# A change to a kernel

A Trainium2 kernel in raw Bass. Each change is traced through the code before it is run; then its result is given, and at the end why.

## The inputs

From the reference program:

~~~python
D_MODEL = 1024
BATCH = 1
SEQ = 1024
DEPTH = 2
SSM_WIDTH = D_MODEL // 2
SSM_GROUP = 16
SSM_GROUPS = SSM_WIDTH // SSM_GROUP
SSM_STATE = 64
DT_MIN = 1e-3
DT_MAX = 1e-1
N_HEADS = 8
QK_NOPE = 64
QK_ROPE = 32
QK_DIM = QK_NOPE + QK_ROPE
V_DIM = 64
Q_LORA = 256
KV_LORA = 128
ROPE_BASE = 10000.0
Q_BLOCK = 128
D_FF = -(-8 * D_MODEL // (3 * 256)) * 256
N_MOD = 6
EPS = 1e-6
IN_SIZES = (SSM_WIDTH, Q_LORA, KV_LORA, QK_ROPE, D_MODEL, D_MODEL)
IN_COLS = SSM_WIDTH + Q_LORA + KV_LORA + QK_ROPE + 2 * D_MODEL
kernel_name = "hybrid_s5_mla_adaln_trunk"
~~~

The reference program's inputs, by name, type and shape:

~~~text
x: float32 [1, 1024, 1024]
c: float32 [1, 1024]
positions: int32 [1, 1024]
w_ada: float32 [2, 1024, 6144]
b_ada: float32 [2, 6144]
norm1_g: float32 [2, 1024]
w_in: float32 [2, 1024, 2976]
ssm_a_re: float32 [2, 32, 64]
ssm_a_im: float32 [2, 32, 64]
ssm_log_dt: float32 [2, 32]
ssm_b_re: float32 [2, 32, 64, 16]
ssm_b_im: float32 [2, 32, 64, 16]
ssm_c_re: float32 [2, 32, 16, 64]
ssm_c_im: float32 [2, 32, 16, 64]
ssm_d: float32 [2, 512]
w_glu: float32 [2, 512, 512]
b_glu: float32 [2, 512]
w_a_out: float32 [2, 512, 1024]
q_norm_g: float32 [2, 256]
w_uq: float32 [2, 256, 768]
kv_norm_g: float32 [2, 128]
w_uk: float32 [2, 128, 512]
w_uv: float32 [2, 128, 512]
w_b_out: float32 [2, 512, 1024]
w_out: float32 [2, 1024, 1024]
norm2_g: float32 [2, 1024]
w_gate: float32 [2, 1024, 2816]
w_up: float32 [2, 1024, 2816]
w_down: float32 [2, 2816, 1024]
final_g: float32 [1024]
~~~

## The kernel

This version passes the check below. Parts that the changes do not touch are left out, as marked.

~~~python
from contextlib import ExitStack
import math
import numpy as np
import concourse.bass as bass
from concourse import mybir
from concourse.alu_op_type import AluOpType as ALU
ACT = mybir.ActivationFunctionType
F32 = mybir.dt.float32
F32R = mybir.dt.float32r
BF16 = mybir.dt.bfloat16
I32 = mybir.dt.int32
P = 128
# ... lines 13 to 21 left out
SSM_GROUP, SSM_STATE = 16, 64
# ... lines 23 to 27 left out
    def __init__(self, sem, per_layer, before=0):
        self.sem, self.per_layer, self.before = sem, per_layer, before
# ... lines 30 to 48 left out
def column_rows(c, b_ada, norm1_g, norm2_g, b_glu, q_norm_g, kv_norm_g, final_g):
    rows = np.zeros((P, b_ada.shape[0], ROWS), np.float32)
    for first, v in ((ROW_B_ADA, b_ada), (ROW_N1, norm1_g), (ROW_N2, norm2_g), (ROW_BGLU, b_glu), (ROW_QN, q_norm_g),
                     (ROW_KVN, kv_norm_g), (ROW_C, c), (ROW_FG, final_g[None])):
        n = v.shape[1] // P
        rows[:, :, first:first + n] = v.reshape(v.shape[0], n, P).transpose(2, 0, 1)
    return rows
# ... lines 56 to 67 left out
def trunk(nc, x, c, positions, pos_q, row_consts, state_space, rope_const, w_ada, w_in, w_glu, w_a_out, w_uq, w_uk, w_uv,
# ... lines 69 to 72 left out
    TT = SEQ // P
    HALF = SEQ // 2
    SSM = w_glu.shape[1]
    G, N_STATE, M = SSM // SSM_GROUP, SSM_STATE, SSM_GROUP
# ... lines 77 to 80 left out
    PAIRS = HEADS // 2
    FT = w_gate.shape[2] // P
    SPLIT = (0, SSM, SSM + Q_LORA, SSM + Q_LORA + KV_LORA, SSM + Q_LORA + KV_LORA + QK_ROPE)
    assert (D, SEQ, SSM, G, N_STATE, M, Q_LORA, KV_LORA, HEADS) == (1024, 1024, 512, 32, 64, 16, 256, 128, 8)
    assert CH * M == P and FT % 2 == 0
# ... lines 86 to 90 left out
    Y_ORDER = (0, 2, 1, 3)
# ... lines 92 to 112 left out
    u_dram = nc.dram_tensor("u_scratch", (G, M, CH, NC), F32, kind="Internal").ap()
    y_dram = nc.dram_tensor("y_scratch", (G, M, CH, NC), F32, kind="Internal").ap()
# ... lines 115 to 119 left out
    with ctx:
# ... lines 121 to 155 left out
        s5p = sb("s5p", [P, 4 * G * M + 4 * G])
        b_st, b_sw, c_st, c_sw = (s5p[:, n * G * M:(n + 1) * G * M].rearrange("p (g m) -> p g m", m=M) for n in range(4))
        a_t = s5p[:, 4 * G * M:4 * G * M + 2 * G].rearrange("p (i g) -> p i g", i=2)
        d_t, ldt = (s5p[:, 4 * G * M + n * G:4 * G * M + (n + 1) * G] for n in (2, 3))
# ... lines 160 to 208 left out
        o_un = sb("o_un", [P, SEQ])
# ... lines 210 to 217 left out
        c_n = sb("c_n", [P, G, M])
# ... lines 219 to 224 left out
        toe = sb("toe", [P, 2, CH, M, 4])
# ... lines 226 to 231 left out
        toe_col = sb("toe_col", [P, M, 4])
        assert where[0] <= zero + 148 * K
        where[0] = tables_at
        m_1 = sb("m_1", [P, 2, 4, CH, M])
        be = sb("be", [P, 2, 4, CH, M])
        m_tmp = sb("m_tmp", [P, 2, 4, CH, M])
# ... lines 238 to 240 left out
        d_col = sb("d_col", [P, G, M])
        toe_g = sb("toe_g", [P, 4, CH, M])
        assert where[0] <= tables_at + 24 * K
        place(8)
        yt = sb("yt", [P, 4, SEQ])
        y_lo_a = sb("y_lo_a", [P, 2, SEQ], F32R)
        place(32)
        y_hi = sb("y_hi", [P, 4, SEQ], F32R)
        glu_s = sb("glu_s", [P, 2, SEQ])
        place(140)
        y_lo_b = sb("y_lo_b", [P, 2, SEQ], F32R)
# ... lines 252 to 316 left out
        ps = ctx.enter_context(nc.psum_tensor("ps", [P, 8, 512], F32))
# ... lines 318 to 320 left out
        def count(name, per_layer, before=0, credit=0):
            counter = Count(ctx.enter_context(nc.semaphore(name)), per_layer, before + credit)
            if credit:
                credits.append((counter, credit))
            return counter
# ... lines 326 to 338 left out
        rows_loaded = [count(f"rows{n}_loaded", 0) for n in range(4)]
# ... lines 340 to 397 left out
        pt_hi_done = count("pt_hi_done", 32 * PAIRS)
        pt_ready = [count("pt0_ready", 16 * PAIRS, credit=1),
                    count("pt1_ready", 16 * PAIRS, credit=1)]
        pv_mm = count("pv_mm", 8 * PAIRS, credit=1)
        o_part = count("o_part", 4 * PAIRS)
        o_sum = count("o_sum", 4 * PAIRS)
        o_norm = count("o_norm", 2 * PAIRS)
        o_hi_done = count("o_hi_done", 2 * PAIRS)
        o_ready = count("o_ready", 2 * PAIRS)
        s5_loaded = count("s5_loaded", 16)
        s5_pe = count("s5_pe", 8, -1, credit=2)
        s5_dve = count("s5_dve", S5_DVE_STEPS)
        s5_act = count("s5_act", 3)
        mat_step = count("mat_step", 6 * 8, credit=1)
        ut_loaded = [count("ut0_loaded", 64 * 4), count("ut1_loaded", 64 * 4)]
        s5_tr = count("s5_tr", 8)
        s5_tr_ev = count("s5_tr_ev", 8)
        toe_col_mm = count("toe_col_mm", 8)
        toe_col_done = count("toe_col_done", 8)
        toe_loaded = count("toe_loaded", 16 * CH * 8)
        toe_ready = count("toe_ready", 8)
        v_mm = count("v_mm", 8)
# ... lines 420 to 426 stand in the diff
        yg_hi_done = count("yg_hi_done", 4)
        yg_ready = count("yg_ready", 4)
        gl_loaded = count("gl_loaded", 32 * KT)
        mg_free = count("mg_free", KT, credit=2)
        mg_step = count("mg_step", 2 * KT)
        mg_hi_done = count("mg_hi_done", KT)
        mg_ready = count("mg_ready", KT)
        x_back = [count("x_back_first", 16), count("x_back_rest", 16)]
        wo_ev = count("wo_ev", KT + 2, credit=2)
        blocks_loaded = [count(f"block{s}_loaded", 16 * LAST) if s not in (0, 6) else
                         count(f"block{s}_loaded", 16 * FT) for s in (0, 1, 2, 3, 6, 7)]
        blocks_loaded[4:4] = (None, None)
        block_sum = count("block_sum", 4 * (LAST - 1))
        block_hi = count("block_hi", 9 * LAST - 1)
        block_lo = count("block_lo", 9 * LAST - 1)
        slot_used = [count("slot0_used", 2 * LAST + 1), count("slot1_used", 2 * LAST),
                     count("slot2_used", 3 * LAST + 1), count("slot3_used", 2 * (LAST - 1), credit=1)]
        tail_used = count("tail_used", 2)
        e1_sum = count("e1_sum", 4)
        e_sum = count("e_sum", 12)
        e_hi = count("e_hi", 16)
        e1_ready = count("e1_ready", 4)
# ... lines 449 to 459 left out
        def wait(eng, counter, l, n):
            if counter.at(l, n) > 0:
                eng.wait_ge(counter.sem, counter.at(l, n))
        def apart(eng):
            eng.sem_inc(waited.sem, 1)
# ... lines 465 to 516 left out
        def block_lo_part(pool, l, f, name, i=0):
            s, r = block_slot(f, name), RAW_SLOT[name]
            pool.wait_ge(block_hi.sem, block_hi.at(l, block_number(f, name) + 1) + 18 * i)
            pool.tensor_tensor(block_view(wlo, s), blocks[:, r, :], block_view(whi, s).bitcast(F32), ALU.subtract)\
# ... lines 521 to 526 left out
        def tail_lo_part(pool, l, name):
# ... lines 528 to 530 left out
            pool.tensor_tensor(e3_hi[:, j, :], blocks[:, r, :], e1_hi[:, j, :].bitcast(F32), ALU.subtract)\
# ... lines 532 to 544 left out
        def split_lo(pool, l, n, q=0, pieces=PLAIN):
            s = n % 2
            pool.wait_ge(w_hi_done.sem, w_hi_done.at(l, n + 1) + 2 * q)
            for dst, src in pieces:
                last = pool.tensor_tensor(dst(wlo[:, s, :]), src(raw[:, s, :]), dst(whi[:, s, :].bitcast(F32)),
                                          ALU.subtract)
# ... lines 551 to 561 left out
            for o, (_, x_l) in zip(outs, xs):
                pe.matmul(o, w_h, x_l, start=False, stop=False)
            return [pe.matmul(o, w_l, x_h, start=False, stop=last) for o, (x_h, _) in zip(outs, xs)]
        def halves(hi, lo, k):
            return [(hi[:, k, t * HALF:(t + 1) * HALF], lo[:, k, t * HALF:(t + 1) * HALF]) for t in range(2)]
        S5_LAG = (6,) * DEPTH
        S5_ORDER = (4, 5, 0, 1, 2, 3, 6, 7)
        def first_group(b):
            return 4 * S5_ORDER[b]
        STEPS = 2 * TT * PAIRS
        U_ORDER = ((2, 0), (2, 1), (0, 0), (0, 1), (1, 0), (1, 1), (3, 0), (3, 1))
        U_BANK = ((2, 3), (4, 5), (0, 1), (7, 6))
        U_TILES = (1, 3, 2, 0)
        U_FIRST = 4
        H_ORDER = [(0, k) for k in range(5)] + [(1, k) for k in range(5)] + [(t, k) for k in range(5, KT) for t in range(2)]
        def rb_bank(l, o):
            return (5, 4 if l == DEPTH else 5, 4, 5)[o]
        def t_tile(o, k):
            if o == 2:
                return t_low[:, k, :] if k < 4 else t_up[:, k - 4, :]
            if o == 3:
                return t_late[:, (k + 4) % 8, :]
# ... lines 584 to 590 stand in the diff
            if step < 0 or step >= STEPS:
                return None
            if g < 6:
                if i == 0:
                    return (None, (VS, 0, 1), (KO, 0, 0), (KO, 0, 1), None, None)[g]
                return ((QO, i, 0), (QO, i, 1), (VS, i, 0), (VS, i, 1), None, None)[g]
            if 9 <= g <= 13 and i + 1 < PAIRS:
                return ((QE, i + 1, 0), (QE, i + 1, 1), (KE, i + 1, 0), None, (KE, i + 1, 1))[g - 9]
            return None
        def pair_sides(i):
            return 8 * i + (2 if i else 0)
        def odd_keys(i, part):
            if i % 2:
                return (kb_hi, kb_lo)[part][:, :]
            return (k_hi, k_lo)[part][:, 1, :]
        def head_keys(i, head, part):
            return odd_keys(i, part) if head else (k_hi, k_lo)[part][:, 0, :]
        def side_number(kind, i, t):
            return pair_sides(i) + {QE: 0, KE: 2, QO: 4, VS: 6, KO: 8}[kind] + t
        def query_number(kind, i, t):
            return 4 * i + (2 if kind == QO else 0) + t
        def key_number(kind, i, t):
# ... lines 613 to 615 left out
        def half_cols(t):
            return slice(t * HALF, (t + 1) * HALF)
        def tile_products(pe, s, bank, hi, lo, kts, n_cols=P, col=0, first=True, last=True):
            kts = list(kts)
            view_h = whi[:, s, :].rearrange("p (k n) -> p k n", n=n_cols)
            view_l = wlo[:, s, :].rearrange("p (k n) -> p k n", n=n_cols)
            for wk, xk in kts:
                end = products(pe, [ps[:, bank, :], ps[:, bank + 1, :]], view_h[:, wk, col:col + P],
                               view_l[:, wk, col:col + P], halves(hi, lo, xk),
                               first and wk == kts[0][0], last and wk == kts[-1][0])
# ... lines 626 to 631 left out
        def _(sp):
# ... lines 633 to 648 left out
            for l in range(DEPTH):
# ... lines 650 to 653 left out
                def tile_unit(n, w, col, kts=KT):
                    src = w[:, col].rearrange("(k p) n -> p k n", p=P)
                    dst = raw[:, n % 2, 0:kts * P].rearrange("p (k n) -> p k n", k=kts)
                    h = kts // 2
                    return [(dst[:, 0:h, :], src[:, 0:h, :]), (dst[:, h:kts, :], src[:, h:kts, :])]
# ... lines 659 to 752 left out
                def scales_back(i, head):
# ... lines 754 to 756 left out
                    if i:
                        wait(sp, o_norm, l, n - 1)
# ... lines 759 to 767 left out
                for i in range(PAIRS):
# ... lines 769 to 774 left out
                    else:
# ... lines 776 to 782 left out
                        for j in range(CH):
                            sp.dma_start(yt[:, :, j * NC:(j + 1) * NC],
# ... lines 785 to 800 left out
                def down_unit(n, rows, d):
                    src = w_down[l][rows, d * 4 * P:(d + 1) * 4 * P].rearrange("(k p) n -> k p n", p=P)
# ... lines 803 to 821 left out
                def load_block(name, f, i=0):
                    tile = f + 2 * i
                    r = RAW_SLOT[name]
                    if name[:2] == "DN":
                        rows = bass.ds((tile - 1 + name.endswith("END")) * P, P)
                        src = w_down[l][rows, HALF * int(name[2]):HALF * (int(name[2]) + 1)]
# ... lines 828 to 893 left out
            for t in range(2):
                for k in range(KT):
                    sp.wait_ge(fin_t.sem, KT * t + k + 1)
                    sp.dma_start(out[k * P:(k + 1) * P, half_cols(t)], fin[:, k, half_cols(t)]).then_inc(out_done.sem, 16)
            sp.wait_ge(out_done.sem, 32 * KT)
        @block.gpsimd
        def _(pool):
# ... lines 901 to 904 left out
            def add_squares(l, occ, t, k):
# ... lines 906 to 910 left out
                total = sq_sum[:, half_cols(t)]
                pool.tensor_tensor(total, sq_ring[:, 2 * t, :] if k == 1 else total, sq_ring[:, 2 * t + k % 2, :],
                                   ALU.add).then_inc(sq_added[t].sem, 1)
            for l in range(DEPTH):
                def matrices(b):
# ... lines 916 to 918 left out
                    def by_powers(v, powers):
                        return v[:, grp, powers].unsqueeze(3).broadcast_to([P, 4, CH, M])
                    def by_channels(v):
                        return v[:, grp, :].unsqueeze(2).broadcast_to([P, 4, CH, M])
# ... lines 923 to 934 left out
                    def outputs():
                        wait(pool, s5_pe, l, b)
                        combine(m_1[:, j], nre, c_st, im, c_sw, slice(0, CH), ALU.subtract)
# ... lines 938 to 952 left out
                for n in range(ahead + 16, U_KR + 1):
                    column_lo(n)
                split_lo(pool, l, U_HEAD, 0, HEAD)
                split_lo(pool, l, U_HEAD + 1, 0, HEAD)
                wait(pool, w_lo_done, l, U_HEAD + 2)
                def rotary_lo(head):
                    wait(pool, kr_hi_done, l, head + 1)
                    low, high = (head_keys(head - 1, 1, part)[64:P, :] for part in (1, 0))
                    pool.tensor_tensor(low, kr_t[64:P, 0, :], high.bitcast(F32), ALU.subtract).then_inc(kr_ready[1].sem, 1)
                def query_lo(kind, i, t):
                    n = query_number(kind, i, t)
                    head = 1 if kind == QO else 0
                    wait(pool, q_hi_done, l, n + 1)
                    pool.tensor_tensor(q_lo[:, head, half_cols(t)], q_f[:, half_cols(t)],
                                       q_hi[:, head, half_cols(t)].bitcast(F32), ALU.subtract).then_inc(q_ready.sem, 1)
                def head_norm(i, head):
                    rows, n = slice(64 * head, 64 * head + 64), 2 * i + head
                    wait(pool, inv_loaded, l, 16 * (n + 1))
                    wait(pool, o_sum, l, 4 * i + 2 * head + 2)
                    pool.tensor_tensor(o_un[rows, :], o_un[rows, :], inv_bc[rows, :], ALU.mult).then_inc(o_norm.sem, 1)
                def head_lo(i, head):
                    rows, n = slice(64 * head, 64 * head + 64), 2 * i + head
# ... lines 975 to 980 stand in the diff
                    for t in range(2):
                        query_lo(QO, i, t)
                    if i == 0:
                        wait(pool, q_ready, l, 4)
                        for n in (1, 2):
                            rotary_lo(n)
                        wait(pool, kr_ready[1], l, 2)
                    if i:
                        head_lo(i - 1, 0)
                    for u in range(2):
                        if i + 1 < PAIRS:
                            split_lo(pool, l, U_HEAD + 2 * (i + 1) + u, 0, HEAD)
                        else:
                            split_lo(pool, l, U_GLU + u)
                    if i:
                        unit_ready(pool, l, U_HEAD + 2 * i + 3)
                        apart(pool)
                        head_norm(i - 1, 1)
                        wait(pool, o_norm, l, 2 * i)
                        apart(pool)
                    if i + 1 < PAIRS:
                        for t in range(2):
# ... lines 1003 to 1014 stand in the diff
                split_lo(pool, l, U_MERGE)
                wait(pool, w_lo_done, l, U_MERGE + 1)
                apart(pool)
                head_norm(PAIRS - 1, 1)
                head_lo(PAIRS - 1, 1)
                wait(pool, o_ready, l, 2 * PAIRS)
                apart(pool)
                for n in range(1, KT):
                    split_lo(pool, l, U_MERGE + n)
                split_lo(pool, l, U_OUT)
                split_lo(pool, l, U_OUT + 1)
                for n in range(KT - 2):
                    split_lo(pool, l, U_OUT + n + 2)
                    if n:
                        for t in range(2):
                            add_squares(l, 1, t, n)
                add_squares(l, 1, 0, KT - 2)
                add_squares(l, 1, 0, KT - 1)
                split_lo(pool, l, U_FFN)
                add_squares(l, 1, 1, KT - 2)
                add_squares(l, 1, 1, KT - 1)
                def e_lo_part(m, j):
                    wait(pool, e_hi, l, 3 * j + m + 3)
                    value, hi, lo = ((t_late[:, j, :], e2_hi[:, j, :], e2_lo[:, j, :]),
                                     (t_late[:, 4 + j, :], e3_hi[:, j, :], e3_lo[:, j, :]),
                                     (t_low[:, j, :], h_hi[:, j, half_cols(1)], h_lo[:, j, half_cols(1)]))[m - 2]
                    pool.tensor_tensor(lo, value, hi.bitcast(F32), ALU.subtract).then_inc(e_ready.sem, 1)
# ... lines 1042 to 1071 left out
        def _(pe):
# ... lines 1073 to 1105 left out
            for l in range(DEPTH):
# ... lines 1107 to 1145 left out
                def batch_states(b):
# ... lines 1147 to 1155 left out
                    for g in range(4):
                        last = pe.matmul(ps[:, 6, g * M:(g + 1) * M], be[:, j, g, :, :].rearrange("p j m -> p (j m)"),
# ... lines 1158 to 1246 left out
                def scores(step):
# ... lines 1248 to 1260 left out
                    for t in range(2):
                        kk = half_cols(t)
                        first = pe.matmul(ps[:, b + t, :], q_hi[:, head, q], head_keys(i, head, 0)[:, kk], start=True, stop=False)
                        if g == 6:
                            first.then_inc(unit_used.sem, 1)
                        pe.matmul(ps[:, b + t, :], q_hi[:, head, q], head_keys(i, head, 1)[:, kk], start=False, stop=False)
                        last = pe.matmul(ps[:, b + t, :], q_lo[:, head, q], head_keys(i, head, 0)[:, kk], start=False, stop=True)
                    last.then_inc(s_mm.sem, 1)
                def transposes(T):
                    wait(pe, p_exp, l, T + 1)
                    if T == 0:
                        wait(pe, side_out, l, 7)
                    for t in range(2):
                        if T:
                            wait(pe, pt_ready[t], l, T)
                        for k in range(4):
                            kt = 4 * t + k
                            last = pe.transpose(ps[:, 4 + t, k * P:(k + 1) * P], probs[:, T % 2, kt * P:(kt + 1) * P],
                                                ident[:, 0:P])
                        last.then_inc(pt_mm.sem, 1)
                def outputs(n, part):
                    i, m = divmod(n // 2, 4)
                    head = m // 2
# ... lines 1284 to 1294 stand in the diff
                        last = pe.matmul(out_, v_both, pt_lo[:, n % 2, k, :], start=False, stop=(k == TT - 1))
                    if part:
                        last.then_inc(pv_mm.sem, 1)
                wait(pe, lat_rb_ready, l, 2)
                wait(pe, lat_ready, l, 3)
                for t in range(2):
                    queries(QE, 0, t, t)
                for t in range(2):
                    keys(0, t, 2 + t)
                queries(QO, 0, 0, 4)
                queries(QO, 0, 1, 5)
                wait(pe, kr_done, l, 2)
                values(0, 0, 6)
                for step in range(STEPS + 4):
                    if 2 <= step < STEPS + 2:
                        transposes(step - 2)
                    if step < STEPS:
                        scores(step)
                    if step >= 4:
                        outputs((step - 4) // 2, step % 2)
                    side = side_of(step)
                    if side:
                        kind, i, t = side
                        wait(pe, side_out, l, side_number(*side))
                        if kind in (QE, QO):
                            queries(kind, i, t, 7)
                        elif kind == VS:
                            values(i, t, 7)
                        else:
                            keys(i, t, 7)
                def glu_products(a, nn, k):
                    return tile_products(pe, a, 4 * a + 2 * nn, y_hi[:, k - k % 2:k - k % 2 + 2, :], (y_lo_a, y_lo_b)[k // 2],
                                         [(k, k % 2)], first=(k == 0), last=(k == Y_ORDER[-1]), n_cols=2 * P, col=nn * P)
                for a in range(2):
# ... lines 1329 to 1335 stand in the diff
                            for k in kts:
                                end = glu_products(a, nn, k)
                            if kts[-1] == Y_ORDER[-1]:
                                end[1].then_inc((glu_mm, unit_used)[nn].sem, 1)
                for t in range(KT):
                    j = t % 2
                    unit_ready(pe, l, U_MERGE + t)
                    wait(pe, mg_free, l, t - 1)
                    if t == 0:
                        wait(pe, glu_sig, l, 2)
                    for k in range(PAIRS):
                        if t == 0:
                            wait(pe, o_ready, l, 2 * (k + 1))
                        tile_products(pe, j, 4 * j + 2, o_hi, o_lo, [(4 + k, k)], first=(k == 0), last=(k == PAIRS - 1))
                    for k in range(4):
                        if t == 0:
                            wait(pe, yg_ready, l, k + 1)
                        end = tile_products(pe, j, 4 * j, yg_hi, yg_lo, [(k, k)], first=(k == 0), last=(k == 3))
                    end[1].then_inc(unit_used.sem, 1)
                for n in range(KT - 2):
                    unit_ready(pe, l, U_OUT + n)
                    wait(pe, wo_ev, l, n - 1)
# ... lines 1358 to 1377 left out
                first_half, second_half = half_cols(0), half_cols(1)
# ... lines 1379 to 1398 left out
                def down_tiles(f, i, banks, tiles):
                    side = (f - 1) % 2
                    for d in tiles:
# ... lines 1402 to 1409 left out
                        end = products(pe, [ps[:, b, :], ps[:, b + 1, :]], block_view(whi, s, d % 4),
                                       block_view(wlo, s, d % 4),
                                       [(hid_hi[side][:, half_cols(t)], hid_lo[side][:, half_cols(t)]) for t in range(2)],
# ... lines 1413 to 1440 left out
                def plain_part(name, t):
# ... lines 1442 to 1445 left out
                    for j in range(4):
                        w_h, w_l, cols_ = block_view(whi, s, j), block_view(wlo, s, j), half_cols(t)
                        pe.matmul(bank, w_h, h_hi[:, k + j, cols_], start=k + j == 0, stop=False)
                        pe.matmul(bank, w_h, h_lo[:, k + j, cols_], start=False, stop=False)
                        end = pe.matmul(bank, w_l, h_hi[:, k + j, cols_], start=False, stop=k + j == KT - 1)
# ... lines 1451 to 1466 left out
                def tail_products(half, d, part):
                    j, hid = TAIL_PLACE[f"DN{d // 4}" + ("", "_END")[part]], 1 - LAST % 2 if part == 0 else LAST % 2
                    cols_ = slice((d % 4) * P, (d % 4 + 1) * P)
                    end = products(pe, [ps[:, TAIL_BANK[half][d], :]], e1_hi[:, j, cols_], e3_hi[:, j, cols_],
                                   [(hid_hi[hid][:, half_cols(half)], hid_lo[hid][:, half_cols(half)])],
# ... lines 1472 to 1580 left out
        def _(act):
            def copy(dst, src):
                return act.activation(dst, src, ACT.Copy)
# ... lines 1584 to 1588 left out
            def square(l, occ, t, k, tile=None):
                wait(act, sq_added[t], l, (KT - 1) * occ + (max(k - 2, 1) if k >= 2 else 0))
                act.activation(sq_ring[:, 2 * t + k % 2, :], x_sb[:, k if tile is None else tile, half_cols(t)], ACT.Square)\
# ... lines 1592 to 1597 left out
            def norm_rows(l, o):
                wait(act, rb_mm, l, o + 1)
                copy(rb[:, half_cols(o)], ps[:, rb_bank(l, o), :]).then_inc(rb_ready.sem, 1)
            def hidden_hi(l, o, k):
                n = h_number(o, k)
                wait(act, t_ready, l, n + 1)
                act.activation(h_hi[:, k, half_cols(o % 2)], t_tile(o, k), ACT.Identity,
# ... lines 1605 to 1632 left out
            for l in range(DEPTH):
# ... lines 1634 to 1652 left out
                for n, (ct, side) in enumerate(U_ORDER):
# ... lines 1654 to 1660 left out
                    copy(u_t[:, ct, half_cols(side)], ps[:, U_BANK[ct][side], :]).then_inc(z_act.sem, 1)
# ... lines 1662 to 1666 left out
                def batch_transposed(b):
                    wait(act, s5_tr, l, b + 1)
                    copy(mt[:, b % 2, :, :], ps[:, 4, :].rearrange("p (g n) -> p g n", g=4)).then_inc(s5_tr_ev.sem, 1)
                def batch_toeplitz(b):
                    wait(act, toe_col_done, l, b + 1)
                    for r in range(CH):
                        act.dma_start(toe[0:P - r * M, b % 2, r, :, :], toe_col[r * M:P, :, :]).then_inc(toe_loaded.sem, 16)
                def batch_by_group(b):
                    wait(act, toe_loaded, l, 16 * CH * (b + 1))
                    copy(toe_g[:, :, :, :], toe[:, b % 2, :, :, :].rearrange("p r m g -> p g r m")).then_inc(toe_ready.sem, 1)
# ... lines 1677 to 1710 left out
                def latent(n):
                    a = LATENT_ORDER[n]
                    wait(act, unit_used, l, U_CKV + n + 1)
                    copy(lat[a][:, :], pair(LATENT_BANK[n]))
# ... lines 1715 to 1720 left out
                def latent_scale(side):
                    wait(act, lat_rb_mm, l, side + 1)
                    copy(lat_rb[side][:, :], pair(2 * side)).then_inc(lat_rb_ready.sem, 1)
                def latent_hi(n):
                    wait(act, lat_t, l, n + 1)
                    copy(latn_hi[:, LATENT_ORDER[n], :], lat[LATENT_ORDER[n]][:, :]).then_inc(lat_hi_done.sem, 1)
# ... lines 1727 to 1747 left out
                split_hi(act, l, U_HEAD + 1, 0, HEAD)
                def rotary_key(head):
                    wait(act, kr_done, l, 3)
                    high = head_keys(head - 1, 1, 0) if head else k_hi[:, 0, :]
                    copy(high[64:P, :], kr_t[64:P, 0, :]).then_inc(kr_hi_done.sem, 1)
                def query_hi(kind, i, t):
                    head = 1 if kind == QO else 0
                    wait(act, side_out, l, side_number(kind, i, t) + 1)
                    copy(q_hi[:, head, half_cols(t)], q_f[:, half_cols(t)]).then_inc(q_hi_done.sem, 1)
                def key_hi(kind, i, t, bank):
                    head = 1 if kind == KO else 0
                    wait(act, side_mm, l, side_number(KE if i else kind, i, t) + 1)
                    copy(head_keys(i, head, 0)[0:64, half_cols(t)], ps[64 * head:64 * head + 64, bank, :])\
                        .then_inc(k_hi_done.sem, 1)
                def value_hi(i, t, bank):
                    wait(act, side_mm, l, side_number(VS, i, t) + 1)
                    copy(v_st[:, 4 * t:4 * t + 4, 0::3, :], ps[:, bank, :].rearrange("p (k a n) -> p k a n", k=4, a=2))\
                        .then_inc(v_hi_done.sem, 1)
                def head_part(M):
                    i, m = divmod(M, 4)
                    head = m // 2
                    rows, rest = (slice(64 * h, 64 * h + 64) for h in (head, 1 - head))
# ... lines 1770 to 1776 stand in the diff
                    copy(o_hi[rows, i, :], o_un[rows, :]).then_inc(o_hi_done.sem, 1)
                for t in range(2):
                    query_hi(QE, 0, t)
                for t in range(2):
                    key_hi(KE, 0, t, 2 + t)
                rotary_key(0)
                table(ACT.Exp)
                for t in range(2):
                    query_hi(QO, 0, t)
                value_hi(0, 0, 6)
                for side in y_stored:
                    wait(act, side, l, 64 * 4)
                for step in range(STEPS + 5):
                    i, g = divmod(step, 2 * TT)
                    if step >= 8 and step % 4 == 0:
                        head_part((step - 8) // 4)
                    side = side_of(step - 1)
                    if side:
                        if side[0] == VS:
                            value_hi(*side[1:], 7)
                        elif side[0] in (KE, KO):
                            key_hi(*side, 7)
                    if 2 <= step < STEPS + 2:
# ... lines 1800 to 1802 left out
                        for t in range(2):
                            wait(act, pt_mm, l, 2 * T + t + 1)
                            copy(pt_hi[:, T // 2 % 2, 4 * t:4 * t + 4, (T % 2) * P:(T % 2 + 1) * P],
                                 ps[:, 4 + t, :].rearrange("p (k n) -> p k n", k=4)).then_inc(pt_hi_done.sem, 1)
                    if 1 <= step <= STEPS:
# ... lines 1808 to 1828 left out
                    if step in Y_STEPS:
                        n = Y_STEPS.index(step)
                        wait(act, s_mm, l, STEPS - TT if n < 2 else STEPS)
                        wait(act, yt_loaded, l, 16 * CH)
                        copy(y_hi[:, Y_ORDER[n], :], yt[:, Y_ORDER[n], :]).then_inc(y_hi_done.sem, 1)
                def glu_hi(n):
                    wait(act, glu_mul, l, n + 1)
                    copy(yg_hi[:, n, :], glu_s[:, n % 2, :]).then_inc(yg_hi_done.sem, 1)
# ... lines 1837 to 1854 left out
                with act.Fori(0, 4) as i:
                    for j in range(2):
                        split_hi(act, l, U_MERGE + j + 2, i)
                        act.wait_ge(mg_step.sem, mg_step.at(l, 2 * j + 2) + 4 * i)
                        copy(mg_hi[:, bass.ds(2 * i + j, 1), :].rearrange("p o n -> p (o n)"), m_sum[:, :])\
# ... lines 1860 to 1891 left out
                def e_hi_part(m, j):
# ... lines 1893 to 1900 left out
                    value, hi = ((t_low[:, j, :], e1_hi[:, j, :]), (t_late[:, j, :], e2_hi[:, j, :]),
                                 (t_late[:, 4 + j, :], e3_hi[:, j, :]), (t_low[:, j, :], h_hi[:, j, half_cols(1)]))[m - 1]
                    copy(hi, value).then_inc(e_hi.sem, 1)
# ... lines 1904 to 1913 left out
                def hid_hi_part(f, t, i=0):
# ... lines 1915 to 1919 left out
                    copy(hid_hi[f % 2][:, half_cols(t)], s_half[:, t, :]).then_inc(hid_hi_done.sem, 1)
# ... lines 1921 to 1927 left out
                def p1_copy(f, i, up_banks):
                    act.wait_ge(slot_used[0].sem, slot_used[0].at(l, 2 * f) + 4 * i)
                    act.wait_ge(c_sum.sem, c_sum.at(l, 5 * (f - 2)) + 10 * i)
                    copy(c_part[:, 0, :], ps[:, up_banks, :]).then_inc(p1_copied.sem, 1)
# ... lines 1932 to 2017 left out
        def _(dve):
            def lo_of(out, value, hi):
                return dve.tensor_tensor(out, value, hi.bitcast(F32), ALU.subtract)
            dve.memset(mean_col[:, :], 1.0 / D).then_inc(dve_const.sem, 1)
            dve.memset(eps_col[:, :], EPS).then_inc(dve_const.sem, 1)
            for rows, v in ((slice(0, 64), -1.0), (slice(64, P), 1.0)):
                dve.memset(sgn[rows, :], v).then_inc(dve_const.sem, 1)
                dve.memset(nsgn[rows, :], -v).then_inc(dve_const.sem, 1)
            for counter, n in credits:
                dve.sem_inc(counter.sem, n)
            def row_products(dst, rows, factors):
                return dve.tensor_tensor_reduce(out=rows, in0=rows, in1=factors, scale=1.0, scalar=0.0,
                                                op0=ALU.mult, op1=ALU.add, accum_out=dst)
            def ada_product(l, n, m, rows=ada_raw, factors=c_bc):
# ... lines 2032 to 2034 left out
                row_products(mod[:, m, k:k + 1], rows[:, k % 2, :], factors[:, :]).then_inc(ada_used.sem, 1)
# ... lines 2036 to 2047 left out
            def reduce_angle(counted, src, tmp, dst):
                counted(dve.tensor_scalar(tmp, src, 1.0 / (2 * math.pi), ROUND, ALU.mult, ALU.add))
                counted(dve.tensor_scalar(tmp, tmp, ROUND, None, ALU.subtract))
# ... lines 2051 to 2068 left out
            def mask_rows(k):
                if k >= 2:
                    dve.wait_ge(mask_step.sem, k - 1)
                dve.scalar_tensor_tensor(mask_t[:, k % 2, :], pos_f[:, :], hi_bias[:, k:k + 1], pos_lo[:, :],
                                         ALU.subtract, ALU.add).then_inc(mask_sum.sem, 1)
# ... lines 2074 to 2114 left out
            def hidden_scaled(l, o, k):
                cols_, n = half_cols(o % 2), h_number(o, k)
                row = ps[:, rb_bank(l, o), :] if o >= 2 else rb[:, cols_]
# ... lines 2118 to 2123 left out
                dve.scalar_tensor_tensor(t_tile(o, k), x_sb[:, k, cols_], (a1, a2)[o // 2][:, k:k + 1], row,
                                         ALU.mult, ALU.mult).then_inc(t_ready.sem, 1)
            def hidden_lo(l, o, k):
                cols_, n = half_cols(o % 2), h_number(o, k)
# ... lines 2128 to 2132 left out
                dve.scalar_tensor_tensor(h_lo[:, k, cols_], t_tile(o, k), mod[:, 3 * (o // 2), k:k + 1],
                                         h_hi[:, k, cols_].bitcast(F32), ALU.add, ALU.subtract).then_inc(h_ready.sem, 1)
# ... lines 2135 to 2139 left out
            for l in range(DEPTH):
# ... lines 2141 to 2188 left out
                while m < 16:
# ... lines 2190 to 2194 left out
                    for part, (x_a, x_b), op in ((0, (0, 1), ALU.subtract), (1, (1, 0), ALU.add)):
# ... lines 2196 to 2207 left out
                s5(dve.tensor_scalar(v[S_NR], pw_re[:, :, 1], 1.0, None, ALU.subtract), False)
# ... lines 2209 to 2214 left out
                for dst, x_a, x_b, op in ((v[S_CR], v[S_NR], pw_im[:, :, 1], ALU.add),
                                          (v[S_CI], pw_im[:, :, 1], v[S_NR], ALU.subtract)):
# ... lines 2217 to 2221 left out
                cr, sci = (v[t].unsqueeze(2).broadcast_to([P, G, M]) for t in (S_CR, S_SCI))
# ... lines 2223 to 2225 left out
                s5(dve.tensor_tensor(bb_sw[:, :, :], tmp[2], b_st[:, :, :], ALU.subtract))
# ... lines 2227 to 2230 left out
                s5(dve.tensor_tensor(d_col[:, :, :], ident[:, P - M:P].unsqueeze(1).broadcast_to([P, G, M]),
                                     d_t[:, :].unsqueeze(2).broadcast_to([P, G, M]), ALU.mult))
                assert n_s5[0] == S5_DVE_STEPS, n_s5[0]
                def rotations(b):
# ... lines 2235 to 2241 left out
                    for side, (x_a, x_b), op in ((0, (0, 1), ALU.subtract), (1, (1, 0), ALU.add)):
# ... lines 2243 to 2245 left out
                def states(b):
# ... lines 2247 to 2254 left out
                    dve.tensor_tensor(toe_col[:, :, :].rearrange("p m g -> p g m"), d_col[:, first_group(b):first_group(b) + 4, :],
                                      ps[:, 6, 0:4 * M].rearrange("p (g m) -> p g m", g=4), ALU.add)\
# ... lines 2257 to 2320 left out
                def key_rotated():
                    wait(dve, kr_done, l, 2)
                    dve.tensor_tensor(kr_t[64:P, 0, :], kr_t[64:P, 0, :], kr_t[64:P, 1, :], ALU.add).then_inc(kr_done.sem, 1)
                def query_rotated(kind, i, t, bank):
                    n = query_number(kind, i, t)
                    wait(dve, side_mm, l, side_number(kind, i, t) + 1)
                    if n >= 2:
                        wait(dve, q_ready, l, n - 1)
                    dve.tensor_tensor(q_f[:, half_cols(t)], ps[:, bank, :], tq[:, half_cols(t)], ALU.mult)\
                        .then_inc(side_out.sem, 1)
                def key_lo(kind, i, t, bank):
                    head = 1 if kind == KO else 0
                    wait(dve, k_hi_done, l, key_number(kind, i, t) + 1)
                    high, low = (head_keys(i, head, part)[0:64, half_cols(t)] for part in range(2))
                    end = lo_of(low, ps[64 * head:64 * head + 64, bank, :], high)
                    if kind == KO or not i:
                        end.then_inc(side_out.sem, 1)
                def value_lo(i, t, bank):
                    wait(dve, v_hi_done, l, 2 * i + t + 1)
                    lo_of(v_st[:, 4 * t:4 * t + 4, 1:3, :], ps[:, bank, :].rearrange("p (k a n) -> p k a n", k=4, a=2),
                          v_st[:, 4 * t:4 * t + 4, 0::3, :]).then_inc(side_out.sem, 1)
                def head_sum(M):
# ... lines 2343 to 2349 stand in the diff
                    if i:
                        wait(dve, inv_stored, l, 16 * (2 * (i - 1) + head + 1))
                    dve.reciprocal(row_inv[:, head, :], row_sum[:, head, :]).then_inc(p_inv.sem, 1)
                for t in range(2):
                    query_rotated(QE, 0, t, t)
                key_rotated()
                for t in range(2):
                    key_lo(KE, 0, t, 2 + t)
                wait(dve, kr_hi_done, l, 1)
                lo_of(k_lo[64:P, 0, :], kr_t[64:P, 0, :], k_hi[64:P, 0, :]).then_inc(kr_ready[0].sem, 1)
                for t in range(2):
                    query_rotated(QO, 0, t, 4 + t)
                wait(dve, mask_loaded, l, 16)
                for step in range(STEPS + 5):
                    i, g = divmod(step, 2 * TT)
                    if step >= 8 and step % 4 == 0:
                        head_sum((step - 8) // 4)
                    side = side_of(step - 1)
                    if side:
                        if side[0] == VS:
                            value_lo(*side[1:], 7)
                        elif side[0] in (KE, KO):
                            key_lo(*side, 7)
                        else:
                            query_rotated(*side, 7)
                    if 2 <= step < STEPS + 2:
                        T = step - 2
                        for t in range(2):
                            wait(dve, pt_hi_done, l, 2 * T + t + 1)
                            at = (slice(None), T // 2 % 2, slice(4 * t, 4 * t + 4), slice((T % 2) * P, (T % 2 + 1) * P))
                            lo_of(pt_lo[at], ps[:, 4 + t, :].rearrange("p (k n) -> p k n", k=4), pt_hi[at])\
                                .then_inc(pt_ready[t].sem, 1)
                    if step < STEPS:
                        wait(dve, s_mm, l, step + 1)
                        apart(dve)
                        s = pair(2 * (step % 2))
                        dve.tensor_tensor_reduce(out=s, in0=s, in1=mask[:, step % TT, :], scale=1.0, scalar=3e38,
                                                 op0=ALU.add, op1=ALU.min, accum_out=neg_max[:, step % 2:step % 2 + 1])\
                            .then_inc(s_max.sem, 1)
                    if side and side[0] == KE:
                        key_lo(KO, *side[1:], 7)
                    if step == 0:
                        value_lo(0, 0, 6)
                    if g == 9:
# ... lines 2394 to 2400 stand in the diff
                        lo_of((y_lo_a, y_lo_b)[q // 2][:, q % 2, :], yt[:, q, :], y_hi[:, q, :]).then_inc(y_ready.sem, 1)
                for n in range(4):
                    wait(dve, glu_sig, l, n + 1)
                    dve.tensor_tensor(glu_s[:, n % 2, :], yt[:, n, :], glu_s[:, n % 2, :], ALU.mult).then_inc(glu_mul.sem, 1)
                    wait(dve, yg_hi_done, l, n + 1)
                    lo_of(yg_lo[:, n, :], glu_s[:, n % 2, :], yg_hi[:, n, :]).then_inc(yg_ready.sem, 1)
                apart(dve)
                with dve.Fori(0, 4) as i:
                    for j in range(2):
                        dve.wait_ge(unit_used.sem, unit_used.at(l, U_MERGE + j + 1) + 2 * i)
                        dve.wait_ge(gl_loaded.sem, gl_loaded.at(l, 32 * (j + 1)) + 64 * i)
                        dve.tensor_tensor(m_ab[:, 0, :], pair(4 * j), gl[:, 0, :], ALU.mult).then_inc(mg_step.sem, 1)
                        dve.tensor_tensor(m_ab[:, 1, :], pair(4 * j + 2), gl[:, 1, :], ALU.mult).then_inc(mg_free.sem, 1)
                        dve.wait_ge(mg_step.sem, mg_step.at(l, 2 * j + 1) + 4 * i)
                        dve.wait_ge(mg_free.sem, mg_free.at(l, j + 1) + 2 * i)
                        dve.tensor_tensor(m_sum[:, :], m_ab[:, 0, :], m_ab[:, 1, :], ALU.add).then_inc(mg_step.sem, 1)
                        dve.wait_ge(mg_hi_done.sem, mg_hi_done.at(l, j + 1) + 2 * i)
                        tile = bass.ds(2 * i + j, 1)
                        lo_of(mg_lo[:, tile, :].rearrange("p o n -> p (o n)"), m_sum[:, :],
                              mg_hi[:, tile, :].rearrange("p o n -> p (o n)")).then_inc(mg_ready.sem, 1)
                for n in range(KT - 2):
                    if n in (0, 2):
# ... lines 2423 to 2439 left out
                def block_sums(f, names, i=0):
                    for name in names:
# ... lines 2442 to 2449 left out
                        elif name == "S2":
# ... lines 2451 to 2454 left out
                            sum_ = dve.tensor_tensor(s2, s1, a11, ALU.subtract)
                        elif name == "S3":
                            for r in (0, 2):
                                dve.wait_ge(blocks_loaded[r].sem, blocks_loaded[r].at(l, 16 * f) + 32 * i)
                            sum_ = dve.tensor_tensor(a21, a11, a21, ALU.subtract)
                        else:
                            dve.wait_ge(blocks_loaded[1].sem, blocks_loaded[1].at(l, 16 * f) + 32 * i)
                            dve.wait_ge(block_lo.sem, block_lo.at(l, block_number(f, "S2") + 1) + 18 * i)
                            sum_ = dve.tensor_tensor(s2, a12, s2, ALU.subtract)
                        sum_.then_inc(block_sum.sem, 1)
                def last_out(n, t):
                    x_tile = x_sb[:, n, half_cols(t)]
# ... lines 2467 to 2475 left out
                dve.tensor_tensor(sh_step[:, :], mod[:, 3, 4:KT], mod[:, 3, 0:4], ALU.subtract).then_inc(sh_ready.sem, 1)
# ... lines 2477 to 2490 left out
                def low_sum(j):
                    dve.tensor_tensor(t_low[:, j, :], t_late[:, 4 + j, :], t_low[:, j, :], ALU.subtract)\
                        .then_inc(e1_sum.sem, 1)
                def upper_sums(j):
                    t12, t22, shift = t_late[:, 4 + j, :], t_late[:, j, :], mod[:, 3, 4 + j:5 + j]
                    dve.scalar_tensor_tensor(t12, t22, sh_step[:, j:j + 1], t12, ALU.add, ALU.subtract)\
                        .then_inc(e_sum.sem, 1)
                    dve.scalar_tensor_tensor(t22, t22, shift, t_low[:, j, :], ALU.add, ALU.subtract).then_inc(e_sum.sem, 1)
                    wait(dve, e_sum, l, 3 * j + 2)
                    dve.scalar_tensor_tensor(t_low[:, j, :], t_up[:, j, :], shift, t22, ALU.add, ALU.subtract)\
# ... lines 2501 to 2504 left out
                def hid_lo_part(f, t, i=0):
                    dve.wait_ge(hid_hi_done.sem, hid_hi_done.at(l, 2 * f + t + 1) + 4 * i)
                    lo_of(hid_lo[f % 2][:, half_cols(t)], s_half[:, t, :], hid_hi[f % 2][:, half_cols(t)])\
# ... lines 2508 to 2590 left out
                def last_down(t, k):
# ... lines 2592 to 2598 left out
                    x_tile = x_sb[:, d, half_cols(t)]
# ... lines 2600 to 2632 left out
            def result(t, k):
                cols_ = half_cols(t)
                dve.scalar_tensor_tensor(fin[:, k, cols_], x_sb[:, k, cols_], cols[:, 0, ROW_FG + k:ROW_FG + k + 1],
# ... lines 2636 to 2675 left out
~~~

## The check

Each version is built for the chip and then run in the instruction-level simulator with its race detector on. The run must end, and the outputs must be finite and agree with the reference within bounds. A version can fail by a data race, a semaphore race, a deadlock, NaN or inf, wrong values, a read of memory that it has not written, or a refusal by the build. The simulator fills memory that was never written with NaN and refuses most reads of bytes that still belong to an earlier tile.

## Change 1, to the kernel above

~~~diff
--- before.py
+++ after.py
@@ -420,7 +420,8 @@
         rot_step = count("rot_step", 18 * 8, credit=1)
         y_gelu = count("y_gelu", 8, credit=1)
         y_hi_done = count("y_hi_done", 4)
-        y_ready = count("y_ready", 4)
+        y_first = count("y_first", 2)
+        y_ready = count("y_ready", 2)
         glu_mm = count("glu_mm", 2)
         glu_sig = count("glu_sig", 4)
         glu_mul = count("glu_mul", 4, credit=1)
@@ -584,7 +585,10 @@
             return t_ring[:, h_number(o, k) % 4, :]
         def h_number(o, k):
             return H_ORDER.index((o, k)) if o < 2 else KT * o + k
-        Y_STEPS = (STEPS - 4, STEPS - 2, STEPS + 2, STEPS + 3)
+        Y_STEPS = (STEPS - 6, STEPS - 2, STEPS + 2, STEPS + 3)
+        LAST_TILES = 4 * PAIRS - 1
+        def output_bank(M):
+            return 7 if M == LAST_TILES else 6
         QE, KE, QO, VS, KO = range(5)
         def side_of(step):
             i, g = divmod(step, 2 * TT)
@@ -975,6 +979,11 @@
                     wait(pool, o_hi_done, l, n + 1)
                     pool.tensor_tensor(o_lo[rows, i, :], o_un[rows, :], o_hi[rows, i, :].bitcast(F32), ALU.subtract)\
                         .then_inc(o_ready.sem, 1)
+                def y_low(n):
+                    q = Y_ORDER[n]
+                    wait(pool, y_hi_done, l, n + 1)
+                    pool.tensor_tensor((y_lo_a, y_lo_b)[q // 2][:, q % 2, :], yt[:, q, :], y_hi[:, q, :].bitcast(F32),
+                                       ALU.subtract).then_inc(y_first.sem, 1)
                 for t in range(2):
                     query_lo(QE, 0, t)
                 for i in range(PAIRS):
@@ -1003,12 +1012,21 @@
                             query_lo(QE, i + 1, t)
                         wait(pool, q_ready, l, 4 * i + 6)
                         apart(pool)
+                    if i == PAIRS - 1:
+                        y_low(0)
+                        wait(pool, y_first, l, 1)
+                        apart(pool)
                     if i:
                         head_lo(i - 1, 1)
                     head_norm(i, 0)
                     if i:
                         wait(pool, o_ready, l, 2 * i)
                         apart(pool)
+                wait(pool, o_norm, l, 2 * PAIRS - 1)
+                apart(pool)
+                y_low(1)
+                wait(pool, y_first, l, 2)
+                apart(pool)
                 head_lo(PAIRS - 1, 0)
                 wait(pool, o_ready, l, 2 * PAIRS - 1)
                 apart(pool)
@@ -1284,11 +1302,11 @@
                     if n % TT == 0:
                         wait(pe, side_out, l, pair_sides(i) + 7 + part)
                     if part == 0:
-                        if n % 2 == 0 and n:
+                        if n % 2 == 0 and n and n // 2 != LAST_TILES:
                             wait(pe, o_sum, l, n // 2)
                         for ready in pt_ready:
                             wait(pe, ready, l, 2 * (n + 1))
-                    out_ = ps[:, 6, (n % 2) * 2 * P:(n % 2 + 1) * 2 * P]
+                    out_ = ps[:, output_bank(n // 2), (n % 2) * 2 * P:(n % 2 + 1) * 2 * P]
                     for k in range(4 * part, 4 * part + 4):
                         v_both = v_st[:, k, 2 * head:2 * head + 2, :].rearrange("p a n -> p (a n)")
                         pe.matmul(out_, v_both, pt_hi[:, n % 2, k, :], start=(k == 0), stop=False)
@@ -1329,7 +1347,10 @@
                     unit_ready(pe, l, U_GLU + a)
                     for kts in (Y_ORDER[:2], Y_ORDER[2:]) if a == 0 else (Y_ORDER,):
                         if a == 0:
-                            wait(pe, y_ready, l, 2 if kts[0] == 0 else 4)
+                            if kts[0] == 0:
+                                wait(pe, y_first, l, 2)
+                            else:
+                                wait(pe, y_ready, l, 2)
                         for nn in range(2):
                             if 2 * a + nn == 3:
                                 wait(pe, o_sum, l, 4 * PAIRS)
@@ -1770,7 +1791,7 @@
                     if i and m % 2 == 0:
                         wait(act, o_ready, l, 2 * (i - 1) + head + 1)
                     wait(act, pv_mm, l, 2 * (M + 1))
-                    copy(o_un[rows, half_cols(m % 2)], ps[rest, 6, :]).then_inc(o_part.sem, 1)
+                    copy(o_un[rows, half_cols(m % 2)], ps[rest, output_bank(M), :]).then_inc(o_part.sem, 1)
                 def head_hi(i, head):
                     rows = slice(64 * head, 64 * head + 64)
                     wait(act, o_norm, l, 2 * i + head + 1)
@@ -2343,7 +2364,7 @@
                     i, m = divmod(M, 4)
                     rows, cols_ = slice(64 * (m // 2), 64 * (m // 2) + 64), half_cols(m % 2)
                     wait(dve, o_part, l, M + 1)
-                    dve.tensor_tensor(o_un[rows, cols_], ps[rows, 6, :], o_un[rows, cols_], ALU.add)\
+                    dve.tensor_tensor(o_un[rows, cols_], ps[rows, output_bank(M), :], o_un[rows, cols_], ALU.add)\
                         .then_inc(o_sum.sem, 1)
                 def head_scale(i, head):
                     wait(dve, p_exp, l, 2 * TT * i + TT * (head + 1))
@@ -2394,7 +2415,7 @@
                         head_scale(i, 0)
                     if i and g == 1:
                         head_scale(i - 1, 1)
-                    if step - 1 in Y_STEPS:
+                    if step - 1 in Y_STEPS[2:]:
                         n = Y_STEPS.index(step - 1)
                         q = Y_ORDER[n]
                         wait(dve, y_hi_done, l, n + 1)
~~~

### Trace

1. The hunks in order.
- Counters: `y_ready` drops from 4 to 2 per layer; `y_first` is new with 2.
- `Y_STEPS[0]` moves from STEPS-4 to STEPS-6; `output_bank(M)` gives bank 7 for M = 15, else 6.
- Pool gains `y_low(n)`, which reads `yt` and `y_hi`, writes `y_lo_a`/`y_lo_b`, and increments `y_first`.
- Pool calls `y_low(0)` inside i = 3 and `y_low(1)` after the loop, each followed by a wait and `apart`.
- PE `outputs` skips the `o_sum` wait for M = 15 and writes `output_bank`.
- PE GLU waits on `y_first` 2, then `y_ready` 2.
- ACT `head_part` and DVE `head_sum` read `output_bank(M)`.
- DVE keeps only the last two y low parts.

2. Numbers. TT = 8, PAIRS = 4, STEPS = 64, Y_STEPS = (58, 62, 66, 67), LAST_TILES = 15. M = 15 is n = 30, 31, issued at PE steps 64 to 67.

3. Counts. Pool increments `y_first` twice per layer. DVE runs `lo_of` at steps 67 and 68 (the range reaches 68), so `y_ready` gets 2, as declared. `y_low(0)` has q = 0 and writes `y_lo_a[:,0]`; `y_low(1)` has q = 2 and writes `y_lo_b[:,0]`. These are the kts (0, 2) that `y_first` 2 gates. DVE covers q = 1 and 3, which `y_ready` 2 gates. All pool operands are in SBUF, and the form matches `head_lo` (F32 inputs, an F32R destination).

4. Is bank 7 free at step 64? Side work uses bank 7 when `side_of` is not None. For i = 3 those are g = 0 to 3, steps 48 to 51, and the last is (VS,3,1), side number 26+6+1 = 33. DVE `value_lo` reads bank 7 after `v_hi_done`, so after ACT's read, and raises `side_out` to 34. In `outputs`, `n % TT == 0` at n = 24 waits `side_out` ≥ 26+7+part = 33, then 34. The part 1 wait at step 53 precedes the n = 30 matmuls on PE, so both readers are done.

5. What goes with the dropped `wait(pe, o_sum, l, 15)`? It protected bank 6 against the reads of M = 14. M = 15 now writes bank 7, so that pair no longer meets. The next bank 6 write is GLU a = 1, nn = 1 (banks 6, 7), behind `wait(pe, o_sum, l, 4 * PAIRS)` = 16, which comes after all ACT and DVE reads of both banks. Inside bank 7, n = 30 finishes its group (steps 64, 65) before n = 31 sets start, so the cleared bits hit no open group. ACT reads after `pv_mm` 32 and DVE after `o_part` 16, one engine at a time.

6. Semaphore ordering of `o_sum` without that wait. Increment 16 (DVE `head_sum(15)`) follows `o_part` 16. Waits for 14 are pool's `head_norm(3,0)` and PE at n = 28. No wait for 15 remains. Was pool's wait for 14 ordered before increments 15 and 16? All increments come from DVE alone in queue order, so one instruction meets each value. No new ambiguity follows from the printed lines.

7. Can the ACT copy at step 58 block? It waits `s_mm` ≥ STEPS-TT = 56, which means scores(55), issued at PE step 55. PE steps up to 55 need `p_exp` up to 54 and `pt_ready` from earlier ACT steps, all before ACT step 58. It also waits on `yt_loaded`. The SP waits before that load (lines 759 to 782) are left out. If the load depended on something ACT does in steps 58 to 60, the run would hang; the printed lines show no such dependence.

8. Does pool's new wait close a cycle? `y_low(0)` waits `y_hi_done` 1 (ACT step 58), ahead of `head_lo(2,1)` and `head_norm(3,0)`. So the question is whether ACT needs `o_ready` 6 before step 58. `head_part(M)` runs at step 8+4M and waits `o_ready` 2(i-1)+head+1 for even m. M = 12 (step 56, head 0) needs 5, from `head_lo(2,0)`, which is ahead of `y_low(0)`. M = 14 (step 64, head 1) needs 6, after step 58. `head_lo(2,1)` follows `y_low(0)` and waits `o_hi_done` 6; the placement of `head_hi` is left out, but that wait existed already. ACT reaches step 58 without pool's later work, provided the unprinted `split_hi` and `head_hi` calls need nothing beyond `head_norm(2,1)`.

9. `y_low(1)`. Pool first waits `o_norm` 7, its own `head_norm(3,0)`, which needs `o_sum` 14 (DVE step 60) and `inv_loaded`. Then it waits `y_hi_done` 2 (ACT step 62). ACT's `head_hi(3,0)` needs `o_norm` 7, which is produced before pool blocks on `y_hi_done`. `head_lo(3,0)` is delayed, and its `o_ready` 7 is consumed by PE only in the merge. Neither direction forms a cycle.

10. Aliased memory. `yt` and `y_lo_a` sit from `place(8)`: 16 KiB of `yt`, then `y_lo_a` at 24 to 32 KiB. `y_hi` is at 32 to 48 and `y_lo_b` at 140. The two-level wait `STEPS - TT if n < 2 else STEPS` indicates that these bytes alias attention tensors: `[:,0]` halves free after score 56, the others after 64. The ACT write of `y_hi[:,0]` keeps its `s_mm` 56 wait, so moving it to step 58 leaves that order in place. Pool's writes of `y_lo_a[:,0]` and `y_lo_b[:,0]` follow `y_hi_done`, hence `s_mm` ≥ 56.

11. Did DVE's position give extra order? Before, these writes ran at DVE steps 61 and 63, after DVE's waits for `s_mm` 62 and 64 and its own earlier work. On pool, `y_low(0)` inherits ACT's state at step 58: `pt_mm` for T = 56, so PE has passed step 57, and `pv_mm` 27. `y_low(1)` inherits ACT step 62: PE's transposes(60), so scores up to 61 are complete, since the Trainium skill's TensorE page states that matmuls complete in program order. If `y_lo_b[:,0]` or `y_lo_a[:,0]` aliased a head 1 tensor read by scores 58 to 63, pool's write would race. The old DVE write of `y_lo_a[:,0]` at step 61 came before scores 62 and 63 were known complete, so those bytes cannot be read by head 1 scores. For `y_lo_b[:,0]` the old write at step 63 had `s_mm` 64 in hand (wait placed earlier in the same step); the new one has only up to 62. The placements that decide this are left out.

12. Pool neighbours. `y_low` reads only bytes that ACT and DMA wrote, each partition on its own core. `yt` is ordered through ACT's `yt_loaded` wait. Each call is followed by a wait on its own completion. Of the slices that `y_low` uses, DVE later reads those of `yt` only, and the readers of the low parts wait on `y_first`.

13. Weighing. No printed line yields a certain fault. The possible ones rank as follows: first a race on `y_lo_b[:,0]` against scores 62 and 63 if it aliases head 1 data, then a semaphore complaint, then a hang through the unprinted `yt` load. The riskiest new printed access is the PE write to bank 7, closed by `wait(pe, side_out, l, pair_sides(i) + 7 + part)` at n = 24, and its reuse is closed by the `o_sum` 16 wait. The forecast is a pass.

Verdict before the run: it passes the check (chance of passing: 66 in 100).

### Result

The version passed the check. It also gave the right result on a Trainium2 chip.

## Why change 1 passed

A near version failed with a data race:

~~~text
RaceCondition: Serialization hazard (Pool instruction with Q7 core 4 reading SBUF partitions 64-79 then Pool instruction with Q7 core 0 reading SBUF partitions 64-79): the earlier instruction is Pool instruction #146 and engine Pool is only synchronized with Pool instructions through #145 when the current instruction issues; two Q7 cores both reading, or both writing, the same 16 SBUF partitions at the same time can corrupt data and hang the Pool engine (seen on trn2 hardware). Make the Pool engine wait for the earlier instruction's completion before it issues the current one.
Earlier instruction:
[cut]
~~~

From that version to this one:

~~~diff
--- before.py
+++ after.py
@@ -1015,4 +1015,6 @@
                     if i == PAIRS - 1:
                         y_low(0)
+                        wait(pool, y_first, l, 1)
+                        apart(pool)
                     if i:
                         head_lo(i - 1, 1)
@@ -1021,5 +1023,9 @@
                         wait(pool, o_ready, l, 2 * i)
                         apart(pool)
+                wait(pool, o_norm, l, 2 * PAIRS - 1)
+                apart(pool)
                 y_low(1)
+                wait(pool, y_first, l, 2)
+                apart(pool)
                 head_lo(PAIRS - 1, 0)
                 wait(pool, o_ready, l, 2 * PAIRS - 1)
~~~

The place most open to breaking was the Pool queue. `y_low` covers all 128 partitions, and it is inserted beside `head_lo` and `head_norm`, which work on 64 rows. The Trainium skill's GPSIMD Engine Reference states that consecutive Pool instructions are no barrier between Q7 cores, and warns of stale reads after another core's write.

The deciding rule comes from the near version's message, which goes further: two cores both reading, or both writing, the same 16 partitions at once is refused. That version lacked the waits; core 4, then core 0, read partitions 64-79 with no completion between. On trn2 this has been seen to corrupt data and hang the engine, as the message says; that kernel was not run on a chip.

The pair is cut from the message. It is likely `y_low(0)`, where core 4 reads its own partitions, followed by `head_lo(i - 1, 1)` on rows 64 to 127.

`wait(pool, y_first, l, 1)` closes this pair. `wait(pool, o_norm, l, 2 * PAIRS - 1)` and `wait(pool, y_first, l, 2)` fence `y_low(1)` on both sides; removing each alone is not run. The base kernel fenced such neighbours likewise, as with `wait(pool, o_norm, l, 2 * i)`.

Bank 7 is cleared by the `side_out` 34 wait at n = 24, and its reuse by `o_sum` 16.

The trace in hindsight. The forecast held, but the risk that the near version exposed was only touched. Step 12 noted each `y_low` is followed by a wait on its completion, without naming the overlap of Q7 cores with the 64-row neighbours, and step 13 ranked a race on `y_lo_b[:,0]` first and called the bank 7 write the riskiest printed access. Step 12's "each partition on its own core" is false across these instructions: the cores are counted from the operand's start partition, so partitions 64-79 fall to core 4 in `y_low` and to core 0 in an instruction on rows 64 to 127. Steps 3 to 5 recount correctly.

Step 9, "`o_ready` 7 is consumed by PE only in the merge": Pool also waits for it, `wait(pool, o_ready, l, 2 * PAIRS - 1)`, and PE's merge waits are 2, 4, 6, 8. Step 7 credits `pt_ready` to ACT steps; DVE increments it, after ACT's `pt_hi_done`, which leaves that step's conclusion standing.

Steps 7, 8, 10 and 11 rested on left-out lines or inferred aliasing. The result settles them: no hang through `yt_loaded`, no reported race on `y_lo_b[:,0]`, no semaphore complaint on `o_sum`.

To carry over. When an instruction is inserted on the Pool queue next to one that covers a different partition range, check that a wait on the earlier one's completion stands on both sides of it, even if the two share no tensor.
